# A change to a kernel

A Trainium2 kernel in Tile. Each change is traced through the code before it is run; then its result is given, and at the end why.

## The inputs

From the reference program:

~~~python
D_MODEL = 1024
BATCH = 1
SEQ = 512
DEPTH = 1
GRID_W = 64
CTX_LEN = 256
HG_HEADS = 4
HG_HEAD_DIM = 128
HG_WIDTH = HG_HEADS * HG_HEAD_DIM
DN_HEADS = 4
DN_HEAD_DIM = 128
DN_WIDTH = DN_HEADS * DN_HEAD_DIM
MIX_WIDTH = HG_WIDTH + DN_WIDTH
HG_CHUNK = 32
DN_CHUNK = 64
CONV_SIZE = 3
N_GROUPS = 4
EXPERTS_PER_GROUP = 4
N_EXPERTS = N_GROUPS * EXPERTS_PER_GROUP
TOP_K_IN_GROUP = 2
EXPERT_FF = 512
NORM_EPS = 1e-6
IN_SPLITS = [HG_WIDTH] * 5 + [DN_WIDTH] * 4 + [DN_HEADS] * 4
IN_COLS = sum(IN_SPLITS)
DEPTH_2 = 2
HEAD_DIM = 64
ROPE_THETA = 10000.0
Q_BLOCK = 128
EPS = 1e-6
N_MOD = 6
DIFF_HEADS = 4
DIFF_QK_DIM = HEAD_DIM
DIFF_V_DIM = 2 * HEAD_DIM
GQA_Q_HEADS = 8
GQA_KV_HEADS = 2
GQA_GROUP = GQA_Q_HEADS // GQA_KV_HEADS
ATTN_IN = DIFF_HEADS * (4 * DIFF_QK_DIM + DIFF_V_DIM) + (GQA_Q_HEADS + 2 * GQA_KV_HEADS) * HEAD_DIM
ATTN_OUT = DIFF_HEADS * DIFF_V_DIM + GQA_Q_HEADS * HEAD_DIM
SGU_DIM = D_MODEL
SGU_GROUPS = 4
SGU_CHUNK = 128
FFN_DIM = 2816
CONV_W = 3
def setup_inputs(seed=0):
    out = dict(first_inputs(seed))
    for name, value in second_inputs(seed + 1).items():
        if name != "x":
            out[name + "_2"] = value
    return out
def setup_inputs(seed=0):
    import zlib
    import numpy as np
    out = dict(_drawn_inputs(seed))
    spreads = {}
    factors = {'ctx': 3.984,
     'c_ctx': 6.634,
     'norm1_w': 7.722,
     'norm2_w': 6.238,
     'hg_norm_w': 8.0,
     'dn_norm_w': 8.0,
     'b_group': 8.0,
     'b_expert': 29.238,
     'final_norm_w': 2.741,
     'diff_lq1_2': 22.328,
     'diff_lq2_2': 3.477,
     'diff_lk2_2': 2.988,
     'diff_subln_2': 13.068,
     'gqa_q_norm_2': 8.0,
     'gqa_k_norm_2': 8.0,
     'sgu_b_s_2': 7.483,
     'ffn_conv_b_2': 19.026,
     'ffn_norm_2': 3.804,
     'diff_lk1_2': 8.0,
     'sgu_v_norm_2': 6.918}
    for name, (base, spread) in spreads.items():
        noise = np.random.default_rng([zlib.crc32(name.encode()), seed]).standard_normal(out[name].shape)
        drawn = base * np.exp(spread * noise) if base else spread * noise
        out[name] = jnp.asarray(drawn.astype(out[name].dtype))
    for name, factor in factors.items():
        out[name] = (out[name] * factor).astype(out[name].dtype)
    return out
~~~

## The kernel

This version passes the check below. Parts that the changes do not touch are left out, as marked.

~~~python
import math
from contextlib import ExitStack, contextmanager
from itertools import chain
import numpy as np
import concourse.bass as bass
import concourse.tile as tile
from concourse.bass import ds
from concourse import mybir
F32 = mybir.dt.float32
F32R = mybir.dt.float32r
BF16 = mybir.dt.bfloat16
I32 = mybir.dt.int32
# ... lines 13 to 18 left out
P = 128
D = 1024
KD = 8
T = 512
TC = 256
EPS = 1e-6
FFN = 2816
def const_arrays():
# ... lines 27 to 40 left out
    names, cols, off = {}, [], 0
    for k, v in cst.items():
        v = v.reshape(P, -1)
        names[k] = (off, v.shape[1])
        cols.append(v)
        off += v.shape[1]
    return names, np.ascontiguousarray(np.concatenate(cols, axis=1), dtype=np.float32)
# ... lines 48 to 90 left out
def feature_major(a):
    return np.asarray(a)[0].T.reshape(KD, P, -1).transpose(1, 0, 2)
def router_layout(inputs):
    w = np.zeros((P, KD, 32), np.float32)
    for n, o in (("w_group", 0), ("w_expert", 4)):
        a = np.asarray(inputs[n])[0].reshape(KD, P, -1).transpose(1, 0, 2)
        w[:, :, o:o + a.shape[2]] = a
    b = np.concatenate([np.asarray(inputs[n]).reshape(1, -1) for n in ("b_group", "b_expert")], axis=1)
    return w.reshape(P, -1), b
def in_turn(parts, most, every, fill=None, newest=False):
    parts, active, turn, more = iter(parts), [], 0, True
    while active or more:
        if more and len(active) < most and turn % every == 0 or not active:
            part = next(parts, None)
# ... lines 105 to 108 left out
        for part in list(active[::-1] if newest else active):
            if next(part, active) is active:
                active.remove(part)
        next(fill or iter(()), None)
    for _ in fill or ():
        pass
def side_by_side(*parts):
    parts = list(parts)
    while parts:
        parts = [p for p in parts if next(p, p) is not p]
        yield
def half_speed(steps):
    for _ in steps:
        yield
        yield
# ... lines 124 to 129 stand in the diff
    for f0 in (0, 11):
        for f in range(f0, f0 + 10, 2):
            up += [((f * P, 256),), ((FFN + f * P, 256),)]
        f = f0 + 10
# ... lines 134 to 141 stand in the diff
UNITS, UNIT_AT = weight_units(), {}
for _n, _us in UNITS.items():
    _o = 0
    for _k0, _nk, _cs in _us:
        UNIT_AT[_n, _k0, _nk, _cs] = _o
        _o += P * _nk * sum(c[1] for c in _cs)
def unit_layout(name, a):
    a = np.asarray(a)
    a = a.reshape(-1, *a.shape[-2:])
    out = []
    for k0, nk, cs in UNITS[name]:
        u = np.concatenate([a[:, k0 * P:(k0 + nk) * P, c:c + n] for c, n in cs], axis=2)
        out.append(u.reshape(len(a), nk, P, -1).transpose(0, 2, 1, 3).reshape(len(a), -1))
    return np.concatenate(out, axis=1)
class Weights:
# ... lines 157 to 160 left out
    def at(self, k0, nk, cols):
        o = UNIT_AT[self.name, self.k + k0, nk, tuple(cols)]
        s = slice(o, o + P * nk * sum(c[1] for c in cols))
# ... lines 164 to 168 left out
class Kern:
# ... lines 170 to 172 left out
        self.cp = pool("cp", 1)
        self.wp = pool("wp", 2)
        self.sp = pool("sp", 2)
        self.ps = pool("ps", 3, space=PSUM)
# ... lines 177 to 182 left out
    def phase(self, mm=0, split=4, raw=None):
        outer = self.scope, self.rawx
        with ExitStack() as self.scope:
            if mm:
                self.mmp = self.pool("mm", mm, space=PSUM)
# ... lines 188 to 195 left out
    def reload(self, t, spilled):
        for k in range(0, KD, 2):
            self.nc.sync.dma_start(t.bitcast(F32)[:, k:k + 2, :], spilled[:, k:k + 2, :])
        return t
    def pool(self, name, bufs=1, **k):
        return self.scope.enter_context(self.tc.tile_pool(name=name, bufs=bufs, side=self.side, **k))
    def split(self, hi, lo, src, hi_eng=None, lo_eng=None):
        nc = self.nc
        if hi_eng is None:
            nc.scalar.copy(hi, src)
# ... lines 206 to 208 left out
    def consts(self):
        nc = self.nc
        cst = self.cp.tile([P, CST.shape[1]], F32, name="cst")
        self.ident = cst[:, 0:P]
        for cols in (slice(0, P), slice(P, CST.shape[1])):
            nc.sync.dma_start(cst[:, cols], self.aps["cst"][:, cols])
            if cols.start == 0:
# ... lines 216 to 225 left out
    def router(self):
        nc = self.nc
        self.wr = self.cp.tile([P, KD, 32], F32, name="wr")
# ... lines 229 to 231 left out
    def rsqrt(self, dst, src, scale=1.0, eps=EPS):
        nc = self.nc
        nc.vector.tensor_scalar(dst, src, scale, eps, op0=ALU.mult, op1=ALU.add)
        nc.gpsimd.tensor_tensor(dst, dst, self.mhalf[:, :dst.shape[-1]], op=ALU.pow)
    def exp_ln(self):
        self.tc.keep_in_program_order(self.nc.scalar.preload_act_table_set("natural_log_exp_and_others"))
    def vectors(self):
        self.vflat = self.cp.tile([P, VEC_COLS], F32, name="vec")
        for cols in (slice(0, 32), slice(32, VEC_COLS)):
            self.nc.sync.dma_start(self.vflat[:, cols], self.aps["vec"][:, cols])
# ... lines 242 to 246 left out
    def silu_cols(self, name, name2):
        nc = self.nc
        cc = self.cp.tile([P, KD, 32], F32, name="cc_" + name)
        nc.vector.memset(cc, 0.0)
        for j, nme in enumerate((name, name2)):
# ... lines 252 to 254 left out
    def matvec_steps(self, cc, w, bias, out, chunks, pool=None, bufs=2, mm=False):
        nc = self.nc
        todo = iter([(ch, half) for ch in chunks for half in range(2)])
        def load():
            ch, half = next(todo, (0, None))
# ... lines 260 to 266 left out
        for ch in chunks:
            bank = lambda shape: self.mmp.tile(shape, F32, name="mm") if mm else \
# ... lines 269 to 276 left out
            ev = self.sp.tile([P, T], F32, name="sq", tag=f"sq{T}", bufs=3)
# ... lines 278 to 323 left out
        if ts.start in (None, 0):
# ... lines 325 to 327 left out
    def msq(self, accs, j0, nt, eps=EPS):
# ... lines 329 to 342 left out
        nt = r.shape[1]
# ... lines 344 to 367 left out
    def norm_mod(self, h, src, bs, w, mod, jsh, jsc, r):
        nc = self.nc
        hi, lo = h
        a = self.sp.tile([P, KD], F32, name="nma")
        nc.vector.scalar_tensor_tensor(a, mod[:, jsc * 8:jsc * 8 + 8, r], 1.0, w, op0=ALU.add, op1=ALU.mult)
        with self.phase():
            tp = self.pool("nm", 4)
            for i, b in enumerate(bs):
                ts = slice(i * 256, i * 256 + 256)
                for k in range(KD):
                    tmp = tp.tile([P, 256], F32, name="nmt")
                    nc.vector.scalar_tensor_tensor(tmp, src[:, k, ts], a[:, k:k + 1], b, op0=ALU.mult, op1=ALU.mult)
                    sh = mod[:, jsh * 8 + k, r:r + 1]
                    nc.scalar.activation(hi[:, k, ts], tmp, AF.Identity, bias=sh)
                    nc.vector.scalar_tensor_tensor(lo[:, k, ts], tmp, sh, hi[:, k, ts].bitcast(F32),
                                                   op0=ALU.add, op1=ALU.subtract)
        return h
    def scale_by(self, x, bs, w):
        for i, b in enumerate(bs):
            for k in range(KD):
                xk = x[:, k, i * 256:i * 256 + 256]
                self.nc.vector.scalar_tensor_tensor(xk, xk, w[:, k:k + 1], b, op0=ALU.mult, op1=ALU.mult)
    def weights(self, name, i=0):
        return Weights(self.aps, name, i)
    def load_raw(self, w, k0, nk, cols):
        n = sum(c[1] for c in cols)
# ... lines 394 to 400 left out
        self.nc.sync.dma_start(rawt[:, :nk * n], w.at(k0, nk, cols))
        return rawt
    def unit(self, w, k0, nk, cols):
        n = sum(c[1] for c in cols)
        rawt = self.early.pop(0) if self.early else self.load_raw(w, k0, nk, cols)
        pieces = []
        step = max(1, 1024 // n)
        for k in range(0, nk, step):
            m = min(step, nk - k)
            self.npiece += 1
            hi = self.wlp.tile([P, 1024], F32R, name="whi")
            lo = self.wlp.tile([P, 1024], F32R, name="wlo")
            src = rawt[:, k * n:(k + m) * n]
            he, le = self.split_on[self.npiece % len(self.split_on)]
            self.split(hi[:, :m * n], lo[:, :m * n], src, he, le)
            v = lambda t: t[:, :m * n].rearrange("p (k c) -> p k c", c=n)
            pieces.append((k, m, v(hi), v(lo)))
        return pieces
    def mm3(self, out, ahi, alo, bhi, blo, start, stop):
        nc = self.nc
        nc.tensor.matmul(out, ahi, bhi, start=start, stop=False)
        nc.tensor.matmul(out, ahi, blo, start=False, stop=False)
        nc.tensor.matmul(out, alo, bhi, start=False, stop=stop)
    def residual(self, x, gate, ob, p, ts=slice(None)):
        self.added = self.nc.vector.scalar_tensor_tensor(x[:, ob, ts], p, gate[:, ob, 0:1], x[:, ob, ts], op0=ALU.mult, op1=ALU.add)
    def gemm_feat(self, w, k0, nk, cols, h, t, halves=False):
        hhi, hlo = h
        ncb = sum(c[1] for c in cols) // P
        ps = [self.mmp.tile([P, t], F32, name="mm") for _ in range(ncb)]
        pieces = self.unit(w, k0, nk, cols)
        for ts in (slice(0, t // 2), slice(t // 2, t)) if halves else (slice(0, t),):
            for kp, m, whi, wlo in pieces:
                for cb in range(ncb):
                    cs = slice(cb * P, cb * P + P)
                    for k in range(m):
                        self.mm3(ps[cb][:, ts], whi[:, k, cs], wlo[:, k, cs], hhi[:, kp + k, ts], hlo[:, kp + k, ts],
                                 kp + k == 0, kp + k == nk - 1)
        return ps
    def out_proj(self, w, ahis, alos, x, gate, last=True, lead=None):
        nk_all = len(ahis)
        acc, bs = None, []
        for oc in range(4):
            p = [self.mmp.tile([P, T], F32, name="mm") for _ in range(2)]
            pieces = lead if lead and oc == 0 else \
                ((k0 + kp, m, whi, wlo) for k0 in range(0, nk_all, 8)
                 for kp, m, whi, wlo in self.unit(w, k0, min(8, nk_all - k0), [(oc * 256, 256)]))
            halves = (slice(0, 256), slice(256, 512)) if last and oc == 3 else (slice(0, T),)
            if len(halves) > 1:
                pieces = list(pieces)
            for ts in halves:
                for k0, m, whi, wlo in pieces:
                    for cb in range(2):
                        for k in range(m):
                            kk = k0 + k
                            self.mm3(p[cb][:, ts], whi[:, k, cb * P:cb * P + P], wlo[:, k, cb * P:cb * P + P],
                                     ahis[kk][:, ts], alos[kk][:, ts], kk == 0, kk == nk_all - 1)
                for cb in range(2):
                    ob = oc * 2 + cb
                    self.residual(x, gate, ob, p[cb][:, ts], ts)
                    if last:
                        acc = self.ssq_add(acc, x[:, ob, ts], ob, T, ts=ts)
                if len(halves) > 1:
                    bs.append(self.rstd(acc, ts.start // P, 2))
        return bs
    def proj_tok(self, w, c0, n, hs, halves=False):
        todo = []
        for h, nt, evac in hs:
            for j0 in range(0, nt, 2):
                todo.append((h, j0, evac, self.mmp.tile([P, 2, n], F32, name="mm")))
        pieces = self.unit(w, 0, KD, [(c0, n)])
        order = [(a, b) for a in todo for b in pieces] if halves else [(a, b) for b in pieces for a in todo]
        for ((hhi, hlo), j0, evac, p), (kp, m, whi, wlo) in order:
            for j in range(2):
                ts = slice((j0 + j) * P, (j0 + j + 1) * P)
                for k in range(m):
                    kk = kp + k
                    self.mm3(p[:, j, :], hhi[:, kk, ts], hlo[:, kk, ts], whi[:, k, :n], wlo[:, k, :n],
# ... lines 478 to 483 stand in the diff
        n = sum(c[1] for c in cols)
        for j0 in range(0, nt, 2):
            p = self.mmp.tile([P, 2, n], F32, name="mm")
            for kp, m, whi, wlo in pieces:
                for j in range(2):
                    ts = slice((j0 + j) * P, (j0 + j + 1) * P)
                    for k in range(m):
                        kk = kp + k
                        self.mm3(p[:, j, :], hhi[:, kk, ts], hlo[:, kk, ts], whi[:, k, :], wlo[:, k, :],
                                 kk == 0 and j == 0, kk == KD - 1 and j == 1)
            evac(j0, p)
            yield
    def new_h(self, pool, t=T):
        hi = pool.tile([P, KD, t], F32R, name=f"hhi{t}")
        lo = pool.tile([P, KD, t], F32R, name=f"hlo{t}")
        return hi, lo
    def to_feature(self, blocks, nt, h, w, done=()):
        nc = self.nc
        his, los, lead = [], [], []
        hhi, hlo = h
        for b, src in enumerate(blocks):
            if b % 4 == 0:
                lead += [(b + kp, m, whi, wlo) for kp, m, whi, wlo in self.unit(w.rows(b), 0, 4, [(0, 256)])]
# ... lines 507 to 511 left out
            hi, lo = (t[:, b, :].rearrange("p (a b) -> p a b", a=nt) for t in (hhi, hlo))
            self.split(hi, lo, p, None, self.nc.gpsimd if b in done else None)
            hi, lo = hhi[:, b, :], hlo[:, b, :]
            his.append(hi)
            los.append(lo)
        return his, los, lead
    def proj_feat(self, w, c0, ncb, hs):
        for h, t, evac in hs:
            for cb, p in enumerate(self.gemm_feat(w, 0, KD, [(c0, ncb * P)], h, t)):
# ... lines 521 to 530 stand in the diff
        nc.scalar.copy(f, p)
        t = pool.tile([P, 2, 256], F32, name="lft", bufs=2)
        nc.vector.scalar_tensor_tensor(t, f, -1.0, f, op0=ALU.mult, op1=ALU.min)
        nc.scalar.activation(t, t, AF.Exp)
        nc.scalar.activation(t, t, AF.Ln, bias=1.0)
        ls = t if lf is None else lf
        nc.vector.scalar_tensor_tensor(ls, f, 0.0, t, op0=ALU.min, op1=ALU.subtract)
        if lf is None:
            self.split(hi, lo, t)
        nc.gpsimd.tensor_sub(f, ls, f)
        nc.scalar.activation(k, f, AF.Exp)
    def hg_first(self, cp, hc, h, w, t, s0):
        nc = self.nc
        v = cp.tile([P, 2, 512], F32, name="cv")
        for d in range(2):
# ... lines 546 to 556 stand in the diff
                nc.tensor.matmul(p, self.c["lt" if d else "gt"], lf[:, j, :], start=True, stop=not other)
                if other:
                    nc.tensor.matmul(p, self.ones, lf[:, 1 - j, :], start=False, stop=True)
                e = cp.tile([P, 512], F32, name="cke", bufs=2)
                nc.scalar.activation(e, p, AF.Exp)
                nc.vector.tensor_mul(k[:, j, :], k[:, j, :], e)
            for half in range(2 - 2 * d):
                def ev(dst):
                    def f(j, ps):
                        nc.scalar.copy(dst[:, j:j + 2, half * 256:half * 256 + 256], ps)
                    return f
                self.proj_tok(w, 512 + half * 256, 256, [(hc, 2, ev(v)), (h, 4, ev(t["v"]))])
                yield
            p = self.ps.tile([P, 4, P], F32, name="aux", tag="aux")
            for hd in range(4):
                hs = slice(hd * P, hd * P + P)
                for j in range(2):
                    nc.tensor.matmul(p[:, hd, :], k[:, j, hs], v[:, j, hs], start=j == 0, stop=j == 1)
            nc.vector.tensor_copy(s0[:, d], p)
            yield
    def hg_gates(self, pool, h, w, t, ox):
        nc = self.nc
        for half in range(2):
            def ev(cb, p):
# ... lines 581 to 591 stand in the diff
        self.exp_ln()
        for hd in range(4):
            kd = pool.tile([P, 4, 2, P], F32, name="hkd", bufs=2)
            hl = [pool.tile([P, 4, 2, P], F32R, name="h" + n, bufs=2) for n in ("hi", "lo")]
            kq = t["kq"][:, hd]
            at = lambda x, j: x[:, j:j + 2].rearrange("p j d e -> p j (d e)")
            yield from self.proj_tok_steps(w, [(1536 + P * hd, P), (2048 + P * hd, P)], h, 4, lambda j, ps:
                                           self.forget_into(pool, ps, at(kd, j), None, at(hl[0], j), at(hl[1], j)))
            for d in range(2):
# ... lines 601 to 603 left out
                nc.scalar.copy(kq[:, 2 * d, :], p.rearrange("p a b -> p (a b)"))
# ... lines 605 to 620 left out
            heads[hd] = {"kd": [kd[:, :, d, :] for d in range(2)], "hi": [hl[0][:, :, d, :] for d in range(2)],
                         "lo": [hl[1][:, :, d, :] for d in range(2)], "kq": kq, "dg": dgt,
                         "v": t["v"][:, :, hd * P:hd * P + P]}
# ... lines 624 to 641 left out
    def hg_core(self, ready, s0, ox, fill=None):
        nc = self.nc
        cp = self.pool("hgk", 1)
# ... lines 645 to 650 left out
        heads = {}
        self.nmul = 0
        def head(h):
            if h not in heads:
                heads[h] = v = dict(ready(h))
# ... lines 656 to 658 left out
                for c in range(4):
                    nc.scalar.mul(v["att"][:, c, :], self.ident, v["dg"][:, c:c + 1])
            return heads[h]
        def finish(h):
            v = head(h)
            sq = cp.tile([P, 4, 2, P], F32, name="hss", bufs=1)
            for i in range(4):
                for d in range(2):
                    s, c = s0[:, d, h, :], i if d == 0 else 3 - i
                    nc.scalar.copy(sq[:, c, d, :], s)
# ... lines 669 to 678 left out
            self.head_out(cp, po, ox[:, :, h * P:h * P + P])
        def unit(h, pair, l0):
            v = head(h)
            kq, cs = v["kq"], slice(pair * 256, pair * 256 + 256)
            e = cp.tile([P, 3, 2, 2, P], F32, name="he", bufs=3)
            ls = range(l0, min(7, l0 + 2))
            for d in range(2):
                pa = ap.tile([P, 2, 2, P], F32, name="harg")
                for c2 in range(2):
                    pf = pa[:, c2].rearrange("p l t -> p (l t)")
                    nc.tensor.matmul(pf, v["hi"][d][:, pair * 2 + c2, :], ha[:, d, l0:l0 + 2, :], start=True, stop=False)
                    nc.tensor.matmul(pf, v["lo"][d][:, pair * 2 + c2, :], ha[:, d, l0:l0 + 2, :], start=False, stop=True)
                ed = e[:, 2 - 2 * d]
                nc.scalar.activation(ed.rearrange("p l c t -> p c l t"), pa, AF.Exp)
                for l in ls:
                    b = 64 >> l
                    view = lambda ap: ap.rearrange("p (n two b) -> p n two b", two=2, b=b)
                    to = lambda ap, by: bass.AP(tensor=ap.tensor, offset=ap.offset, ap=[ap.ap[0], ap.ap[1], [by + b, 2], ap.ap[3]])
                    el = [view(e[:, z, l - l0].rearrange("p c t -> p (c t)")) for z in (2 - 2 * d, 1 - d)]
                    self.nmul += 1
                    (nc.gpsimd if self.nmul % 3 == 0 else nc.vector).tensor_mul(to(el[1], 512), el[0], to(view(kq[:, d, cs]), T))
                if l0 == 6:
                    nc.vector.tensor_copy(v["g"][d][:, pair * 2:pair * 2 + 2].unsqueeze(2),
                                          ed[:, 1, :, (0 if d else P - 1):(1 if d else P)])
                    nc.vector.tensor_mul(v["ec"][d][:, cs].rearrange("p (c t) -> p c t", t=P), ed[:, 1],
                                         kq[:, 1, cs].rearrange("p (c t) -> p c t", t=P))
            yield
            yield
            psm = sp.tile([P, 2, 2, P], F32, name="hS")
            for l in ls:
                b = 64 >> l
                for c2 in range(2):
                    nc.tensor.matmul(psm[:, l - l0, c2, :], e[:, 1, l - l0, c2, :], to(view(e[:, 0, l - l0, c2, :]), 1024),
                                     start=True, stop=True)
            for l in ls:
                nc.vector.copy_predicated(v["att"][:, pair * 2:pair * 2 + 2, :],
                                          sb[:, l, :].unsqueeze(1).to_broadcast([P, 2, P]), psm[:, l - l0])
            if pair and l0 == 6:
                yield from finish(h)
        in_turn((unit(h, pair, l0) for h in range(4) for pair in range(2) for l0 in (0, 2, 4, 6)), 4, 1, fill)
# ... lines 719 to 755 left out
    def proj_ab(self, pool, w, h, t):
        nc = self.nc
        nt = t // P
        ab = pool.tile([P, nt, 16], F32, name="ab")
        tmp = pool.tile([P, t], F32, name="abt")
        def ev(cb, p):
            nc.scalar.copy(tmp, p)
# ... lines 763 to 768 left out
    def conv_tok(self, pool, dst, y, blk, nt, norm, scale=1.0):
# ... lines 770 to 785 left out
    def dn_conv(self, pool, w, h, t, which, dst, lat):
        nc = self.nc
        for half in range(2):
            def ev(cb, p):
                b = which * 4 + half * 2 + cb
                tap = lambda i, j: self.vec("dn_conv_w", (i * 3 + j) * 12 + b, (i * 3 + j) * 12 + b + 1)
                y = pool.tile([P, t], F32, name="cvy", bufs=3)
                nc.scalar.activation(y, p, AF.Identity, scale=tap(1, 1), bias=0.0)
                if lat:
                    yg = y.rearrange("p (r c) -> p r c", c=64)
                    pg = p.rearrange("p (r c) -> p r c", c=64)
                    for i in range(3):
                        for j in range(3):
                            if (i, j) == (1, 1):
                                continue
                            r0, r1 = max(0, 1 - i), min(8, 9 - i)
                            c0, c1 = max(0, 1 - j), min(64, 65 - j)
                            nc.vector.scalar_tensor_tensor(
                                yg[:, r0:r1, c0:c1], pg[:, r0 + i - 1:r1 + i - 1, c0 + j - 1:c1 + j - 1],
                                tap(i, j), yg[:, r0:r1, c0:c1], op0=ALU.mult, op1=ALU.add)
                else:
                    nc.vector.scalar_tensor_tensor(y[:, 1:], p[:, :t - 1], tap(1, 0), y[:, 1:],
                                                   op0=ALU.mult, op1=ALU.add)
                    nc.vector.scalar_tensor_tensor(y[:, :t - 1], p[:, 1:], tap(1, 2), y[:, :t - 1],
                                                   op0=ALU.mult, op1=ALU.add)
                hd = half * 2 + cb
                self.conv_tok(pool, dst[:, :, hd * P:hd * P + P], y, b, t // P, which < 2,
                              P ** -0.5 if which == 0 else 1.0)
# ... lines 814 to 822 left out
    DN_BUFS = {"r": 3, "e": 4, "a": 4, "at": 4, "ti": 4, "xi": 4, "y": 4, "xf": 3, "tb": 3, "res": 3, "qk": 2,
               "kd": 2, "vb": 2, "vn": 2, "oc": 1, "kkc": 4, "qkc": 4}
    def dn_chunk(self, pool, d, c, x, ab, s, po, finish=None, zero=False, last=False):
# ... lines 826 to 834 left out
        mmt = lambda: self.mmp.tile(full, F32, name="mm")
# ... lines 836 to 841 left out
        def set_blocks(dst, d, l, p, n):
            b = 64 >> l
            for o in range(0, P, 2 * b):
                rows, cols = slice(o + d * b, o + d * b + b), slice(o + b - d * b, o + 2 * b - d * b)
# ... lines 846 to 858 left out
        if ("kk", c) not in x:
            for n, l in (("kk", "kT"), ("qk", "qT")):
                if l in x:
                    p = mmt()
                    mm4(p, x[l][:, :, cs], x["kT"][:, :, cs])
                    dst = pool.tile(full, F32, name=f"dn{n}c", bufs=self.DN_BUFS[n + "c"])
# ... lines 865 to 867 left out
        nc.vector.tensor_mul(a, a, x["kk", c][0])
# ... lines 869 to 1008 left out
    def dn_core(self, op, xc, x, ab, s0, ox, fill=None):
        nc = self.nc
        cp = self.pool("dnk", 1)
# ... lines 1012 to 1015 left out
        def first(chunk):
# ... lines 1017 to 1047 left out
    def gather_slots(self, pool, oh, hh, name):
# ... lines 1049 to 1051 left out
        for k in range(KD):
# ... lines 1053 to 1059 left out
            dst = x[-1][:, k % 2].rearrange("p i n s -> p i (n s)")
            (nc.vector.tensor_copy if k % 4 == 3 else nc.scalar.copy)(dst, p)
        return x
    def hidden(self, pool, x, i, wg, wu, bufs=2):
        nc = self.nc
        pp = []
        for w in (wg, wu):
            p = self.mmp.tile([P, 512], F32, name="mm")
            for k0 in (0, 4):
                for kp, m, whi, wlo in self.unit(w, k0, 4, [(0, 512)]):
                    for k in range(m):
                        kk = k0 + kp + k
# ... lines 1072 to 1090 left out
    def down(self, pool, a, wd, ysd, slot, bufs=2):
        nc = self.nc
        ahi, alo = a
        py = [self.mmp.tile([P, 512], F32, name="mm") for _ in range(2)]
        for k0 in (0, 2):
            for kp, m, whi, wlo in self.unit(wd, k0, 2, [(0, D)]):
                k, kk = 0, k0 + kp
# ... lines 1098 to 1127 left out
    def moe(self, dp, hhi, late, ysd, x, bs, mod, fill):
# ... lines 1129 to 1136 left out
        with self.phase():
# ... lines 1138 to 1140 left out
            plg = self.mmp.tile([P, T], F32, name="mm")
            for i, b in enumerate(bs):
                j0, ts = 2 * i, slice(i * 256, i * 256 + 256)
# ... lines 1144 to 1151 left out
                        p = self.mmp.tile([P, 2, 2, P], F32, name="mm")
# ... lines 1153 to 1157 left out
            ev = self.sp.tile([P, T], F32, name="sq", tag=f"sq{T}", bufs=3)
# ... lines 1159 to 1195 left out
        mm = rp.tile([P, 4, 16], F32, name="mmask")
# ... lines 1197 to 1214 left out
        nc.vector.scalar_tensor_tensor(posm, pos, 1.0, mm, op0=ALU.add, op1=ALU.mult)
# ... lines 1216 to 1280 left out
    def moe_overflow(self, dp, hh, ysd, tw, posm, ovl):
# ... lines 1282 to 1285 left out
        with tc.If(nov > 0), self.phase():
# ... lines 1287 to 1294 left out
            with tc.For_i(0, nov) as i, self.phase():
# ... lines 1296 to 1306 left out
                w = lambda n: self.weights(n, e)
# ... lines 1308 to 1310 left out
    def rope(self, pool, x, nh, t0):
# ... lines 1312 to 1315 left out
        for j in range(4):
            xj = x[:, j].rearrange("p h (e two) -> p h e two", two=2)
# ... lines 1318 to 1322 left out
            nc.vector.tensor_add(x[:, j], x[:, j], t.rearrange("p h e two -> p h (e two)"))
# ... lines 1324 to 1333 left out
    def stack(self, pool, src, nt, both, name, bufs=4):
        nc = self.nc
        st = pool.tile([P, nt, 3, 64], F32R, name=f"st{nt}", bufs=2)
        nc.scalar.copy(st[:, :, 0, :], src)
# ... lines 1338 to 1341 left out
        for b in range(1 + both):
            o = pool.tile([P, nt * P], F32R, name=f"{name}{b}", bufs=bufs)
            for j0 in range(0, nt, 4):
# ... lines 1345 to 1348 left out
                (nc.vector.tensor_copy if b else nc.scalar.copy)(o[:, j0 * P:(j0 + n) * P],
# ... lines 1350 to 1367 left out
    def transpose_p(self, pool, p):
        nc = self.nc
        pt = pool.tile([P, 6, P], F32, name="pT", bufs=4)
        for a, n in ((0, 3), (3, 3)):
# ... lines 1372 to 1374 left out
            (nc.vector.tensor_copy if a else nc.scalar.copy)(pt[:, a:a + n, :], tp)
        return pt
    def attention_proj(self, kp, qp, hcs):
        nc = self.nc
        w = self.weights("attn_w_in_2")
        t = {}
        for pool, n, nt, width in ((kp, "k1", 6, 256), (kp, "k2", 6, 256), (kp, "va", 6, 512), (kp, "kv", 6, 256),
                                   (qp, "qa", 4, 512), (qp, "qb", 4, 512)):
            t[n] = pool.tile([P, nt, width], F32, name=n)
        t["q1"], t["q2"] = (t["qa"].rearrange("p j (h two e) -> p j h two e", two=2, e=64)[:, :, :, i, :] for i in range(2))
        hd = lambda ap: ap.rearrange("p j (h e) -> p j h e", e=64)
        kb = hd(t["kv"][:, :, 0:128])
        sc = self.pool("atmp", 1)
        self.rt = sc.tile([P, 512], F32, name="rt")
        nc.sync.dma_start(self.rt, self.aps["rope"])
# ... lines 1390 to 1423 stand in the diff
        cp = self.pool("acore", 1)
        self.scp = self.pool("asc", 2, space=PSUM)
        avp = self.pool("aav", 1, space=PSUM)
        lamv = cp.tile([P, 4, 64], F32, name="lamv")
        for i, n in enumerate(("diff_lq1_2", "diff_lk1_2", "diff_lq2_2", "diff_lk2_2")):
            nc.sync.dma_start(lamv[:, i, :], self.aps[n][0:1, :].partition_broadcast(P))
        sub = cp.tile([P, P], F32, name="subln")
# ... lines 1431 to 1439 left out
        heads = {}
        def head(i):
            if i in heads:
                return heads[i]
            if i < 4:
                if i % 2 == 0:
                    self.gk = self.stack(cp, t["kv"][:, :, i // 2 * 64:i // 2 * 64 + 64], 6, True, "kg", 1)
                heads[i] = {"qk": [(self.stack(cp, t["qb"][:, :, j * 64:j * 64 + 64], 4, False, "qs")[0], self.gk)
                                   for j in (2 * i, 2 * i + 1)],
                            "v": t["kv"][:, :, 128 + i // 2 * 64:192 + i // 2 * 64]}
            else:
                hs = slice((i - 4) * 64, (i - 3) * 64)
                heads[i] = {"qk": [(self.stack(cp, t[q][:, :, i - 4, :], 4, False, "qs")[0],
                                    self.stack(cp, t[k][:, :, hs], 6, True, "ks")) for q, k in (("q1", "k1"), ("q2", "k2"))],
                            "v": t["va"][:, :, (i - 4) * P:(i - 3) * P]}
            return heads[i]
        order = (0, 1, 4, 5, 6, 7, 2, 3)
        def unit(n, qt):
            i = order[n]
            hd = head(i)
            if qt == 0:
                hd["av"] = avp.tile([P, 4, P], F32, name="av")
                hd["sum"] = cp.tile([P, 4, 2], F32, name="asum", bufs=2)
            av, sm = hd["av"], hd["sum"]
            ps = [self.softmax_exp(cp, self.scores(q, k, qt), sm[:, qt, j:j + 1]) for j, (q, k) in enumerate(hd["qk"])]
            if qt == 0 and n < 7:
                head(order[n + 1])
            yield
            if i >= 4:
                c = cp.tile([P, 1], F32, name="drec", bufs=4)
                nc.vector.reciprocal(c, sm[:, qt, 1:2])
                nc.vector.scalar_tensor_tensor(c, c, nlam, sm[:, qt, 0:1], op0=ALU.mult, op1=ALU.mult)
                nc.vector.tensor_scalar(c, c, -1e35, None, op0=ALU.max)
                nc.scalar.mul(ps[1], ps[1], c)
                nc.gpsimd.tensor_add(ps[0], ps[0], ps[1])
                yield
                pt = self.transpose_p(cp, ps[0])
                yield
                yield
                for k in range(6):
                    nc.tensor.matmul(av[:, qt, :], pt[:, k, :], hd["v"][:, k, :], start=k == 0, stop=k == 5)
                if qt == 3:
                    self.diff_out(cp, t["qa"], i - 4, av, sm, sub)
                return
            pts = [self.transpose_p(cp, p) for p in ps]
            yield
            yield
            for k in range(6):
                for j, pt in enumerate(pts):
                    nc.tensor.matmul(av[j * 64:j * 64 + 64, qt, :], hd["v"][:, k, :], pt[:, k, :],
                                     start=k == 0, stop=k == 5, tile_position=(0, j * 64))
            if qt == 3:
                self.gqa_out(cp, t["qb"][:, :, i * P:i * P + P], av, sm)
        in_turn((unit(n, qt) for n in range(8) for qt in range(4)), 3, 1, None, True)
    def gqa_out(self, pool, o, av, sm):
# ... lines 1495 to 1501 left out
        nc.scalar.copy(o, p)
# ... lines 1503 to 1522 left out
    def sgu(self, x, h, hz, gate):
        nc = self.nc
        nt = T // P
        gp = self.pool("sgu", 1)
        ws = gp.tile([P, 4, P], F32, name="ws")
        nc.gpsimd.dma_start(ws, self.aps["sgu_w_s_2"][0].rearrange("g p q -> p g q"))
        vn = gp.tile([P, D], F32, name="vn")
        nc.gpsimd.dma_start(vn, self.aps["sgu_v_norm_2"][0:1, :].partition_broadcast(P))
        wst = gp.tile([P, 4, P], F32, name="wst")
        p = self.ps.tile([P, 4, P], F32, name="aux", tag="aux")
        for g in range(4):
# ... lines 1534 to 1543 stand in the diff
            nc.scalar.activation(junk, z[:, j, D:], AF.Square, accum_out=ss[:, j:j + 1])
        rs = gp.tile([P, nt], F32, name="grs")
        self.rsqrt(rs, ss, 1.0 / D)
        for j in range(nt):
            v = z[:, j, D:]
            nc.vector.scalar_tensor_tensor(v, v, rs[:, j:j + 1], vn, op0=ALU.mult, op1=ALU.mult)
            for half in range(2):
                p = self.ps.tile([P, 2, 256], F32, name="aux", tag="aux")
                for g in range(2):
                    gg = half * 2 + g
                    nc.tensor.matmul(p[:, g, :], wst[:, gg, :], z[:, j, D + gg * 256:D + gg * 256 + 256],
                                     start=True, stop=True)
                for g in range(2):
                    gg = half * 2 + g
# ... lines 1558 to 1560 left out
        w = self.weights("sgu_w_out_2")
        his, los, lead = self.to_feature([z[:, :, i * P:i * P + P] for i in range(KD)], nt, hz, w)
        return self.out_proj(w, his, los, x, gate, lead=lead)
    def conv_ffn(self, l, x, h, gate, fill=iter(())):
        nc = self.nc
        fp = self.pool("ffn", 2)
        hhi, hlo = h
        wu, wd = self.weights("ffn_w_up_2", l), self.weights("ffn_w_down_2", l)
        acc = None
        for half in range(2):
            ahis, alos = [], []
            nblk = 11
            f0 = half * nblk
            f = f0
            while f < f0 + nblk:
# ... lines 1576 to 1579 left out
                for ui, cols in enumerate(units):
                    pair = self.gemm_feat(wu, 0, KD, cols, h, T, f + ui == 0)
                    for cb in range(2):
# ... lines 1583 to 1590 left out
                        nc.scalar.activation(y, p, AF.Identity, scale=cw[1], bias=cb_)
# ... lines 1592 to 1595 left out
                        if isg:
                            sg = fp.tile([P, T], F32, name="csg", bufs=3)
                            nc.scalar.activation(sg, y, AF.Silu)
# ... lines 1599 to 1608 left out
                for _ in range(1 + (f < 8)):
                    next(fill, None)
            bs = self.out_proj(wd.rows(f0), ahis, alos, x, gate, half == 1)
        return bs
    def load_x(self, pool, src, t, name):
        x = name if pool is self.sp else pool.tile([P, KD, t], F32, name=name)
        acc = None
        for k in range(0, KD, 2):
# ... lines 1617 to 1620 left out
    def final_out(self, x, bs, w, out):
        nc = self.nc
        for i, b in enumerate(bs):
            ts = slice(i * 256, i * 256 + 256)
            for k in range(KD):
                nc.scalar.mul(x[:, k, ts], x[:, k, ts], w[:, k:k + 1])
            for k, n in ((0, 2), (2, 2), (4, 2), (6, 2)):
                xk = x[:, k:k + n, ts]
# ... lines 1629 to 1632 left out
                nc.sync.dma_start(out[:, k:k + n, ts], xk)
def build(tc, aps):
    nc = tc.nc
    with ExitStack() as ctx:
# ... lines 1637 to 1639 left out
        next(vectors)
        next(consts)
# ... lines 1642 to 1644 left out
        ada0 = lambda f, chunks, *a: f(cc2, K.weights("ada_w_2"), K.vec("ada_b_2", 0, 48), mod0, chunks, *a)
        w, w_mod = K.weights("w_in"), K.weights("w_mod")
# ... lines 1647 to 1649 left out
        hcd = [sd.tile([P, KD, TC], F32, name="hcd" + n) for n in ("hi", "lo")]
        ysd = sd.tile([T + P, D], F32, name="ysd")
        mn = K.vec("mix_norm_2", 0, 8)
        with K.phase():
            mp = K.pool("mix")
            oxh = mp.tile([P, 4, 512], F32, name="oxh")
            with ExitStack() as hstack:
                h = K.new_h(hstack.enter_context(tc.tile_pool(name="h", bufs=1, side="right")))
                with K.phase():
# ... lines 1659 to 1661 left out
                    with K.phase(4, 3):
                        hc = K.new_h(K.pool("hpc"), TC)
                        K.side = "right"
                        with K.phase():
                            xp = K.pool("xp")
                            with K.phase():
                                wm = K.matvec_steps(cc, w_mod, K.vec("b_mod"), mod, range(4), K.pool("mv"), 4)
                                next(wm)
                                xc, accc = K.load_x(xp, aps["ctx"], TC, "xcT")
                                next(consts)
                                next(vectors)
                                for _ in range(4):
                                    next(wm)
                                r = K.msq(accc, 0, 2)
                                K.pow_half(r)
                                for _ in wm:
                                    pass
                            K.norm_mod(hc, xc, [K.spread(r)], n1, mod, 0, 1, 1)
                        with K.phase():
                            K.side = None
                            K.split_on = [(None, None)]
                            first = K.hg_first(K.pool("hgc"), hc, h, w, t, hs0)
                            K.side = "right"
                            with tc.issue_after(K.loaded.ins):
                                next(first)
                                next(first)
                                x, acc = K.load_x(K.sp, aps["x"], T, t["kq"].rearrange("p h c t -> p (h c) t")[:, 0:KD, :])
                            K.norm_mod(h, x, K.rstds(acc, T), n1, mod, 0, 1, 0)
                            with tc.issue_after(K.loaded.ins):
                                K.router()
                                next(first)
                            K.side = None
                            wm = K.matvec_on_dve(K.pool("mv"), cc, w_mod, K.vec("b_mod"), mod, range(4, 7))
                            for _ in first:
                                next(wm, None)
# ... lines 1697 to 1699 left out
                        with K.phase():
# ... lines 1701 to 1703 left out
                            for _ in K.dn_ctx(mp, tp, hc, w, dnd):
                                next(lat, None)
                                next(wm, None)
# ... lines 1707 to 1709 left out
                    with K.phase(2, 2, 0):
                        heads = {}
                        prep = K.hg_prep(K.pool("hgt"), h, w, t, heads)
                        def ready(i):
                            while i not in heads:
                                next(prep)
                            return heads[i]
# ... lines 1717 to 1721 left out
                st = dstack.enter_context(tc.tile_pool(name="dst", bufs=1))
# ... lines 1723 to 1731 left out
            x = K.reload(xp.tile([P, KD, T], F32, name="xT"), aps["x"])
            with K.phase(4):
                h = K.new_h(K.pool("hp"))
                his, los, lead = K.to_feature([o[:, :, i * P:i * P + P] for o in (oxh, oxd) for i in range(4)], 4, h,
                                              K.weights("w_out"))
                cp = K.pool("hcp")
                z = cp.tile([P, D], F32, name="zero")
# ... lines 1739 to 1744 left out
                bs = K.out_proj(K.weights("w_out"), his, los, x, mod[:, 16:24, :], lead=lead)
        hstack = ExitStack()
        hhi = hstack.enter_context(tc.tile_pool(name="hh", bufs=1)).tile([P, 4, D], F32R, name="hthi")
        hc = [hhi.rearrange("p j (k t) -> p (j k) t", t=TC)[:, k:k + KD, :] for k in (0, KD)]
        def reload_hc():
            for a, b in zip(hc, hcd):
# ... lines 1751 to 1753 left out
        with K.phase():
            K.wlp = K.pool("wl", 4)
            with K.phase(5, 0, 4):
                K.moe(sd, hhi, reload_hc, ysd, x, bs, mod, lambda pool: ada0(K.matvec_steps, range(5, 6), pool, 2, True))
            qp, st = right(qstack, "qst"), right(astack, "astore")
            with K.phase(4, 0, 1):
                hl = K.pool("hp")
                K.side = "right"
                with K.phase():
# ... lines 1763 to 1768 left out
                    wn = K.sp.tile([P, KD], F32, name="wn")
# ... lines 1770 to 1772 left out
                t = K.attention_proj(st, qp, (hc, h))
# ... lines 1774 to 1777 left out
        with K.phase(4):
            hp = K.pool("hp")
            with K.phase():
                his, los, lead = K.to_feature([t[n][:, :, i * P:i * P + P] for n in ("qa", "qb") for i in range(4)], 4,
                                              K.new_h(K.pool("ho")), K.weights("attn_w_out_2"), range(4, 8))
                bs = K.out_proj(K.weights("attn_w_out_2"), his, los, x, mod0[:, 16:24, :], lead=lead)
                qstack.close()
            for l, mod in enumerate((mod0, mod1)):
# ... lines 1786 to 1790 left out
                with K.phase():
                    mv = K.pool("mv")
                    fill = chain(*(K.matvec_on_dve(mv, cc2, K.weights("ada_w_2", i), K.vec("ada_b_2", 48 * i, 48 * i + 48), m, chs, 2, 4)
# ... lines 1794 to 1821 left out
~~~

## The check

Each version is built for the chip and then run in the instruction-level simulator with its race detector on. The run must end, and the outputs must be finite and agree with the reference within bounds. A version can fail by a data race, a semaphore race, a deadlock, NaN or inf, wrong values, a read of memory that it has not written, or a refusal by the build. The simulator fills memory that was never written with NaN and refuses most reads of bytes that still belong to an earlier tile. Tile gives a tile its slot at its first write; tiles of one tag take their slots in the order in which the code first writes them, while other ready work may be reordered; a deadlock over slots is found when the kernel is built. The race detector takes semaphore waits and drains, with what follows from them, as order. Queue order serves between TensorE's matmuls and transposes, except in the row-tile case below; on another engine it does not order a compute instruction's write after an earlier compute instruction's read, whatever the distance. It also counts as data races, when nothing orders them, two engines on one PSUM bank and 32-partition quadrant, reads included; two matmuls from different row tiles of one tiling mode into one bank and quadrant; and two Pool instructions in which different Q7 cores both read or both write the same 16 partitions, the cores being counted from each operand's start partition. A wait on an engine's compute instruction covers its earlier compute instructions. Most reads of SBUF or PSUM bytes last written under another tensor's name are refused, padding included.

## Change 1, to the kernel above

~~~diff
--- before.py
+++ after.py
@@ -124,6 +124,7 @@
 def weight_units():
     cols = lambda n, width=256: [((c, width),) for c in range(0, n, width)]
     rows8 = lambda cs: [(0, KD, c) for c in cs]
+    wide = lambda starts: [(k, 4, ((c, 512),)) for c in starts for k in (0, 4)]
     out = [(k, 4, ((0, 256),)) for k in (0, 4)] + rows8(cols(D)[1:])
     mod = [(k, 4, c) for c in cols(6 * D, 512) for k in (0, 4)]
     up = []
@@ -134,8 +135,9 @@
         up.append(((f * P, P), (FFN + f * P, P)))
     heads = [((1536 + P * i, P), (2048 + P * i, P)) for i in range(4)]
     return {"w_mod": mod, "ada_w_2": mod, "w_out": out, "attn_w_out_2": out, "sgu_w_out_2": out,
-            "w_in": rows8(cols(4608) + heads + [((4624 - P, P),)]),
-            "attn_w_in_2": rows8(cols(2304)), "sgu_w_in_2": rows8(cols(2 * D)),
+            "w_in": rows8(cols(1024) + cols(4096)[10:] + heads + [((4624 - P, P),)]) + wide(range(1024, 2560, 512)) + wide([4096]),
+            "attn_w_in_2": rows8(cols(2304)[8:]) + wide(range(0, 2048, 512)),
+            "sgu_w_in_2": rows8(cols(1536)[4:]) + wide([0, 512, 1536]),
             "w_gate": [(k, 4, ((0, 512),)) for k in (0, 4)], "w_up": [(k, 4, ((0, 512),)) for k in (0, 4)],
             "w_down": [(k, 2, ((0, D),)) for k in (0, 2)], "ffn_w_up_2": rows8(up),
             "ffn_w_down_2": [(f + k, n, c) for f in (0, 11) for c in cols(D) for k, n in ((0, 8), (8, 3))]}
@@ -478,6 +480,17 @@
                              kk == 0 and j == 0, kk == KD - 1 and j == 1)
         for h, j0, evac, p in todo:
             evac(j0, p)
+    def proj_wide(self, w, c0, hs):
+        todo = [(h, j, evac, self.mmp.tile([P, 512], F32, name="mm")) for h, nt, evac in hs for j in range(nt)]
+        for k0 in (0, 4):
+            for kp, m, whi, wlo in self.unit(w, k0, 4, [(c0, 512)]):
+                for (hhi, hlo), j, evac, p in todo:
+                    ts = slice(j * P, j * P + P)
+                    for k in range(m):
+                        kk = k0 + kp + k
+                        self.mm3(p, hhi[:, kk, ts], hlo[:, kk, ts], whi[:, k, :], wlo[:, k, :], kk == 0, kk == KD - 1)
+        for h, j, evac, p in todo:
+            evac(j, p)
     def proj_tok_steps(self, w, cols, h, nt, evac):
         hhi, hlo = h
         pieces = self.unit(w, 0, KD, cols)
@@ -521,10 +534,7 @@
                 evac(cb, p)
     def tok_into(self, dst, h, w, c0, func=AF.Copy):
         nc = self.nc
-        for half in range(2):
-            def ev(j, ps):
-                nc.scalar.activation(dst[:, j:j + 2, half * 256:half * 256 + 256], ps, func)
-            self.proj_tok(w, c0 + half * 256, 256, [(h, dst.shape[1], ev)])
+        self.proj_wide(w, c0, [(h, dst.shape[1], lambda j, ps: nc.scalar.activation(dst[:, j, :], ps, func))])
     def forget_into(self, pool, p, k, lf=None, hi=None, lo=None):
         nc = self.nc
         f = pool.tile([P, 2, 256], F32, name="lff", bufs=2)
@@ -546,11 +556,10 @@
             lf = cp.tile([P, 2, 512], F32, name="clf", bufs=2)
             k = cp.tile([P, 2, 512], F32, name="ck", bufs=2)
             self.exp_ln()
-            for half in range(2):
-                hs = slice(half * 256, half * 256 + 256)
-                self.proj_tok(w, 1536 + 512 * d + half * 256, 256,
-                              [(hc, 2, lambda j, ps: self.forget_into(cp, ps, k[:, :, hs], lf[:, :, hs]))])
-                yield
+            two = lambda ap: ap.rearrange("p (a b) -> p a b", a=2)
+            self.proj_wide(w, 1536 + 512 * d,
+                           [(hc, 2, lambda j, ps: self.forget_into(cp, two(ps), two(k[:, j, :]), two(lf[:, j, :])))])
+            yield
             for j in range(2):
                 p = self.ps.tile([P, 512], F32, name="aux", tag="aux")
                 other = (d == 0) == (j == 0)
@@ -581,11 +590,8 @@
                 nc.scalar.activation(t["kq"][:, half * 2 + cb, 1, :], p, AF.Silu)
             self.proj_feat(w, half * 256, 2, [(h, T, ev)])
             yield
-        for half in range(2):
-            def evg(j, ps):
-                nc.scalar.activation(ox[:, j:j + 2, half * 256:half * 256 + 256], ps, AF.Silu)
-            self.proj_tok(w, 1024 + half * 256, 256, [(h, 4, evg)])
-            yield
+        self.tok_into(ox, h, w, 1024, AF.Silu)
+        yield
         self.gate_weight(pool, ox, "hg_norm_w")
     def hg_prep(self, pool, h, w, t, heads):
         nc = self.nc
@@ -1390,34 +1396,39 @@
         wq = sc.tile([P, 2, 64], F32, name="wqk")
         nc.gpsimd.dma_start(wq[:, 0, :], self.aps["gqa_q_norm_2"][0:1, :].partition_broadcast(P))
         nc.gpsimd.dma_start(wq[:, 1, :], self.aps["gqa_k_norm_2"][0:1, :].partition_broadcast(P))
-        def run(c0, dst, scale=1.0, halves=False):
+        def run(c0, dst, halves=False):
             nt = dst.shape[1]
             def ev(j, ps):
-                if scale != 1.0:
-                    nc.scalar.mul(dst[:, j:j + 2], hd(ps), scale)
-                else:
-                    nc.scalar.copy(dst[:, j:j + 2], ps)
+                nc.scalar.copy(dst[:, j:j + 2], ps)
             self.proj_tok(w, c0, 256, [(hcs[nt == 4], nt, ev)], halves)
+        def wide(c0, dsts, scale=1.0):
+            nt, n = dsts[0].shape[1], 512 // len(dsts)
+            def ev(j, ps):
+                for i, dst in enumerate(dsts):
+                    p = ps[:, i * n:i * n + n]
+                    if scale != 1.0:
+                        nc.scalar.mul(dst[:, j], p.rearrange("p (h e) -> p h e", e=64), scale)
+                    else:
+                        nc.scalar.copy(dst[:, j], p)
+            self.proj_wide(w, c0, [(hcs[nt == 4], nt, ev)])
         for a, b in ((0, 2), (2, 6)):
             run(2048, t["kv"][:, a:b], halves=a > 0)
             self.head_rms(sc, kb[:, a:b], b - a, 2, wq[:, 1, :])
             if a:
                 self.rope(sc, kb[:, a:b], 2, 0)
-                for i in range(2):
-                    run(1536 + 256 * i, t["qb"][:, :, 256 * i:256 * i + 256])
+                wide(1536, [t["qb"]])
                 qb = hd(t["qb"])
                 self.head_rms(sc, qb, 4, 8, wq[:, 0, :])
                 self.rope(sc, qb, 8, 0)
                 nc.scalar.mul(t["qb"], t["qb"], 0.125)
-                for i, n in enumerate(("q1", "q2")):
-                    run(256 * i, t[n], 0.125)
+                wide(0, [t["q1"], t["q2"]], 0.125)
+                for n in ("q1", "q2"):
                     self.rope(sc, t[n], 4, 0)
-            for i, n in enumerate(("k1", "k2")):
-                run(512 + 256 * i, t[n][:, a:b])
-                if a:
+            wide(512, [t[n][:, a:b] for n in ("k1", "k2")])
+            if a:
+                for n in ("k1", "k2"):
                     self.rope(sc, hd(t[n][:, a:b]), 4, 0)
-            for i in range(2):
-                run(1024 + 256 * i, t["va"][:, a:b, 256 * i:256 * i + 256])
+            wide(1024, [t["va"][:, a:b]])
         return t
     def attention_core(self, t):
         nc = self.nc
@@ -1534,10 +1545,13 @@
             nc.tensor.transpose(p[:, g, :], ws[:, g, :], self.ident)
         nc.vector.tensor_copy(wst, p)
         z = gp.tile([P, nt, 2 * D], F32, name="z")
-        for c0 in list(range(D, 2 * D, 256)) + list(range(0, D, 256)):
+        w = self.weights("sgu_w_in_2")
+        for c0 in (D, D + 256):
             def evac(j, ps):
                 nc.scalar.activation(z[:, j:j + 2, c0:c0 + 256], ps, AF.Gelu)
-            self.proj_tok(self.weights("sgu_w_in_2"), c0, 256, [(h, nt, evac)], c0 == D)
+            self.proj_tok(w, c0, 256, [(h, nt, evac)], c0 == D)
+        for c0 in (D + 512, 0, 512):
+            self.tok_into(z[:, :, c0:c0 + 512], h, w, c0, AF.Gelu)
         ss = gp.tile([P, nt], F32, name="gss")
         for j in range(nt):
             junk = gp.tile([P, D], F32, name="gjunk")
~~~

### Trace

1. Hunks in order.
- `weight_units`: replaces some 256-column units of `w_in`, `attn_w_in_2` and `sgu_w_in_2` by pairs of 4x512 units.
- New `proj_wide`: one `mm` tile `[P, 512]` per token block, and two units of four k-blocks each.
- `tok_into`: two `proj_tok` halves become one `proj_wide`.
- `hg_first`: the two gate projections of each direction become one `proj_wide`, and the two yields become one.
- `hg_gates`: two yielding halves become one `tok_into` and one yield.
- `attention_proj`: pairs of `run` become `wide`.
- `sgu`: columns 1024 and 1280 stay narrow; 1536, 0 and 512 become wide.

2. Do the unit keys meet the requests? In `w_in`, `cols(1024)` gives 0 to 768, `cols(4096)[10:]` gives 2560 to 3840, and wide units start at 1024, 1536, 2048 and 4096. `hg_gates` asks for 0 and 256, then wide 1024. `hg_first` asks for wide 1536 and 2048, and narrow 512 and 768. `heads` still serves `hg_prep`. `proj_wide` looks up `(k0, 4, ((c0, 512),))`, which is the form `wide` lists. For attention the requests are narrow 2048 and wide 1536, 0, 512, 1024, all present. For `sgu`, `cols(1536)[4:]` gives 1024 and 1280, and wide covers 1536, 0 and 512. The columns asked by the omitted `w_in` callers and any `early` loads are unseen.

3. `proj_wide` arithmetic. With n = 512, `step = 1024 // 512 = 2`, so a unit gives pieces kp = 0 and kp = 2, m = 2. First trip: k0 = 0, kk = 0, start is true. Middle trip: k0 = 4, kp = 0, kk = 4, neither flag. Last trip: kp = 2, k = 1, kk = 7, stop is true. The output is `[P, 512]` fp32, 2048 bytes, one whole bank per tile, so one group's start clears only its own bank, as the Trainium skill's PSUM page describes. The accumulation is sound.

4. Slots. A raw unit holds 4*512 = 2048 columns, equal to 8*256. The pieces stay `[P, 1024]`, two per unit, as before. Four token blocks now need four live `mm` banks. `attention_proj` is under `K.phase(4, 0, 1)`, which supplies four, and all four are evacuated after the last matmul. `hg_first` under `K.phase(4, 3)` uses two for `hc`. The calls to `hg_gates` and `sgu` lie in omitted lines, so their phase cannot be confirmed.

5. Shapes of the attention evacuations. `wide(0, [q1, q2], 0.125)` gives n = 256; `dst[:, j]` is `[P, 4, 64]`, and the rearranged `p` is `[P, 4, 64]`. `wide(512, ...)` has nt = 2, then 4, with `hcs[nt == 4]` choosing context, then latent. `wide(1024, ...)` and `wide(1536, ...)` copy `[P, 512]`. Each rope follows the writes of the tile it rotates. These agree.

6. `forget_into` in `hg_first`: `two(ps)` turns `[P, 512]` into `[P, 2, 256]`, matching `f` and `t`. `two(k[:, j, :])` and `two(lf[:, j, :])` are the same shape, and j = 0, 1 fill both blocks. The lambda is called before `k` or `lf` is rebound. The values are fine.

7. The yields of `hg_first` need a count, because its caller steps it by hand. The caller runs `next(first)`, `next(first)`, then `x, acc = K.load_x(...)`, then `K.norm_mod(h, x, ...)`, then `next(first)` again. Before the change, with d = 0: call 1 stopped after columns 1536, call 2 stopped after columns 1792. Both use `hc` only. Call 3, after `norm_mod`, did the `lf` sums and the first `self.proj_tok(w, 512 + half * 256, 256, [(hc, 2, ev(v)), (h, 4, ev(t["v"]))])`, the first that reads `h`.

8. After the change, with d = 0: call 1 runs `proj_wide(w, 1536, ...)` and stops at the single `yield`. Call 2 resumes there, runs `for j in range(2)` with the `lt` matmuls and the Exp, then enters `for half in range(2 - 2 * d)`, which is `range(2)`, and at half = 0 runs that `proj_tok`, then yields. So the second `next(first)` issues matmuls for four token blocks whose stationary operands are `hhi[:, kk, ts]` and `hlo[:, kk, ts]` of `h`. Does another yield separate them? The lines between are all printed, in the hunk and after it, and none yields.

9. Is `h` written earlier? It comes from `h = K.new_h(hstack.enter_context(...))`, which only makes the two tiles. The preceding printed `norm_mod` is `K.norm_mod(hc, xc, ...)`, which writes `hc`. The writer of `h` is `K.norm_mod(h, x, K.rstds(acc, T), n1, mod, 0, 1, 0)`, and it needs `x`, whose load is coded after the second `next(first)`. The omitted lines 1659 to 1661 come before `x` is loaded and before `mod` is computed, so they have nothing to fill `h` with.

10. Can the scheduler repair the order? Dependencies are recorded as instructions are traced. The read is traced before the write, so the later write becomes a write after a read of the tile, and never a producer for it. `tc.issue_after(K.loaded.ins)` only queues the traced instructions behind a load; it adds no edge from `norm_mod`. The read is of a tile with no writer, on every schedule.

11. The remaining steps of `first`: call 3 does half = 1 on a written `h`, and the closing loop does the `s0` products and d = 1, where `range(0)` skips `h`. Only token columns 0 to 255 of `t["v"]`'s width are affected. In `hg_gates` one yield fewer moves work earlier in `lat`, whose consumer is omitted, but `h` is written by then.

12. Weighing: the certain fault is the premature read of `h`, both halves of the pair, for all 512 tokens. It comes before anything in attention or `sgu`. The likely form is a refused read of memory that nothing has written; less likely, the build objects to a tile with no first write, or NaN reaches `t["v"]`. The forecast is a failure by an unwritten read.

Verdict before the run: it reads memory that it has not written, or goes out of bounds (chance of passing: 3 in 100).

### Result

The version read memory that it had not written, or went out of bounds.

~~~text
RuntimeError: Attempt to read data for sbuf tensor hhi512_97 (id: 14) accessed memory that's uninitialized
~~~

## Trying a fix

Step 8 found it. The message's `hhi512_97` carries the name `hhi{t}` that `new_h` gives at `T = 512`, so it is the first half of `h`, read by the second `next(first)`. The two merged yields are made two again, which also keeps the closing loop's `wm` count.

~~~diff
--- before.py
+++ after.py
@@ -560,4 +560,5 @@
             self.proj_wide(w, 1536 + 512 * d,
                            [(hc, 2, lambda j, ps: self.forget_into(cp, two(ps), two(k[:, j, :]), two(lf[:, j, :])))])
+            yield
             yield
             for j in range(2):
~~~

Call 2 now only passes from one yield to the next, so the first `proj_tok` on `h` falls in call 3, after `norm_mod` has written both halves. Each direction has its former number of yields again. The failing version was built and reached the simulator, so the unit keys and bank counts held there. What remains is a later fault hidden by this one, such as the shorter `lat` from `hg_gates`; that weighs little. Chance of passing: 88 in 100.

The patched version passed the check.

The run confirms the cause: the read of `h` now falls in call 3, and no second fault appeared (the patched version was not run on a chip). The added `yield` cures the fault and gives up no merged projection. By the code it could also stand after the loop with the `gt` and `lt` sums (not run). That `lat` is shorter because of `hg_gates` was a guess at left-out lines.

## Why change 1 failed

The simulator refuses a matmul's read of SBUF that nothing has written, and outside loops Tile's own dependencies make a read wait only for a write traced before it. Each `next` runs `hg_first` to its next `yield`. Before the change, the yield after each half of the d = 0 gate projection kept the `h` projection out of the first two calls.

A chip would be harmed: by the code, the read is recorded before the write, so the matmuls would multiply stale SBUF into `t["v"]` (not run).

The trace in hindsight. The forecast was right. Steps 7 to 9 decided it: the yields were counted by hand, and the read of `h` was placed before `norm_mod`.

One false detail is in step 11: "moves work earlier in `lat`, whose consumer is omitted". The consumer is printed, `next(lat, None)` inside the `K.dn_ctx` loop; what is omitted is how `lat` is built, so linking it to `hg_gates` was a guess. Three smaller slips did not change the verdict: step 8 speaks of the `lt` matmuls, but `self.c["lt" if d else "gt"]` takes `gt` at d = 0; and the "token columns" of step 11 are feature columns, since the tokens of `t["v"]` lie on the partitions and the middle axis; and step 10 is too wide, since `tc.issue_after` queues only the instructions traced on the engine of `K.loaded.ins`.

Step 4 left the phases of `hg_gates` and `sgu` open, and step 2 the other `w_in` callers and the `early` loads. The patched version adds one `yield` and leaves the units and `proj_wide` as they were, so its pass settles these doubts for the check.

To carry over. When a change adds, moves, merges or drops a `yield` in a generator that its caller steps with a fixed number of `next` calls, recount what each call now runs, and check that every tile it reads is written by code traced earlier.
